# A change to a kernel

A Trainium2 kernel in raw Bass for eight cores. Each change is traced through the code before it is run; then its result is given, and at the end why.

## The inputs

From the reference program:

~~~python
D_MODEL = 1024
BATCH = 8
SEQ = 2048
DEPTH = 1
DEC_BATCH = 128
DEC_SEQ = 1
PAST_LEN = 16384
D_A = D_MODEL // 2
G_A = 4
GC_A = D_A // G_A
WINDOWS = (2, 4, 8, 16)
POOL_BUF = max(WINDOWS) - 1
D_B = D_MODEL // 2
G_B = 4
C_B = D_B // G_B
CHUNK = 128
D_IN = 2 * D_A + 3 * D_B + 2 * D_MODEL
EPS = 1e-6
def setup_inputs(seed: int = 0) -> dict:
    key = jax.random.key(seed)
    ks = jax.random.split(key, 24)
    f = jnp.float32
    nrm = lambda k, s, sc: jax.random.normal(k, s, f) * sc
    return {
        "x_prompt": nrm(ks[0], (BATCH, SEQ, D_MODEL), 1.0),
        "x_sample": nrm(ks[1], (DEC_BATCH, DEC_SEQ, D_MODEL), 1.0),
        "state_pool": nrm(ks[2], (DEPTH, DEC_BATCH, POOL_BUF, D_A), 0.6),
        "c_prompt": nrm(ks[3], (BATCH, D_MODEL), 1.0),
        "c_sample": nrm(ks[4], (DEC_BATCH, D_MODEL), 1.0),
        "w_ada": nrm(ks[5], (DEPTH, D_MODEL, 3 * D_MODEL), 0.5 * D_MODEL ** -0.5),
        "b_ada": nrm(ks[6], (DEPTH, 3 * D_MODEL), 0.02),
        "norm_gain": 1.0 + nrm(ks[7], (DEPTH, D_MODEL), 0.05),
        "w_in": nrm(ks[8], (DEPTH, D_MODEL, D_IN), D_MODEL ** -0.5),
        "pool_w": nrm(ks[9], (DEPTH, G_A, GC_A, GC_A), GC_A ** -0.5),
        "pool_b": nrm(ks[10], (DEPTH, G_A, GC_A), 0.02),
        "pool_scale": 1.0 + nrm(ks[11], (DEPTH, D_A), 0.1),
        "sgu_ln_g": 1.0 + nrm(ks[12], (DEPTH, D_B), 0.05),
        "sgu_ln_b": nrm(ks[13], (DEPTH, D_B), 0.02),
        "sgu_w": nrm(ks[14], (DEPTH, G_B, CHUNK, CHUNK), CHUNK ** -0.5),
        "sgu_b": 1.0 + nrm(ks[15], (DEPTH, G_B, CHUNK), 0.1),
        "w_branch_a": nrm(ks[16], (DEPTH, D_A, D_MODEL), D_A ** -0.5),
        "w_branch_b": nrm(ks[17], (DEPTH, D_B, D_MODEL), D_B ** -0.5),
        "w_out": nrm(ks[18], (DEPTH, D_MODEL, D_MODEL), D_MODEL ** -0.5),
        "final_gain": 1.0 + nrm(ks[19], (D_MODEL,), 0.05),
    }
~~~

## The kernel

This version passes the check below. Parts that the changes do not touch are left out, as marked.

~~~python
import numpy as np
import concourse.bass as bass
import concourse.mybir as mybir
from concourse.bass_utils import run_bass_kernel_spmd
F32, BF16 = mybir.dt.float32, mybir.dt.bfloat16
AF = mybir.ActivationFunctionType
ALU = mybir.AluOpType
D = 1024
T = 2048
NS = 16
DA = 512
DIN = 4608
PBUF = 15
EPS = 1e-6
WINDOWS = (2, 4, 8, 16)
C_A, C_GA, C_U, C_V, C_GB, C_MA, C_MB = 0, 512, 1024, 1536, 2048, 2560, 3584
NCOL = NS + T
PIECES = ((0, 414), (414, 828), (828, 1240), (1240, 1652), (1652, 2064))
PCOL = 414
SAMPLE = 16
K_SHIFT, K_SCALE, K_NG, K_PB, K_PSC, K_LNG, K_LNB, K_W00, K_INVC, K_ALL = 0, 8, 16, 24, 28, 32, 36, 40, 44, 108
NC_MOD, NC_GATE = 17, 33
SBUF_BASE = 16512
SBUF_LIMIT = 229344
O_HT = SBUF_BASE
O_XHI = O_HT + 8 * NCOL * 2
O_C = O_XHI + 8 * D * 4
O_UG = O_C + 8 * NCOL * 2
O_SGA = O_UG + 4 * NCOL * 2
O_RING = O_SGA + 4 * NCOL * 2
N_SLOT, SLOT = 7, 8192
O_CONST = O_RING + N_SLOT * SLOT
TEMP = 14464
O_TEMP = SBUF_LIMIT - TEMP
WEIGHTS = ("scale0", "scale1", "a", "shift0", "shift1", "v", "u", "gb", "ga",
           "ma0", "mb0", "bab0", "ma1", "mb1", "bab1", "gate0", "gate1", "out0", "out1")
class Count:
    def __init__(self):
        self.total, self.place = {}, {}
    def up(self, sem, key, by=1):
        self.total[sem] = self.total.get(sem, 0) + by
        self.place[sem, key] = self.total[sem]
        return by
    def at(self, sem, key):
        return self.place.get((sem, key), 1)
class Waits:
    def __init__(self, engine):
        self.engine, self.passed = engine, {}
    def wait_ge(self, sem, value):
        if self.passed.get(sem.name, 0) < value:
            self.engine.wait_ge(sem, value)
            self.passed[sem.name] = value
# ... lines 53 to 61 left out
    for half in range(2):
# ... lines 63 to 68 left out
def emit(count):
    nc = bass.Bass("TRN2", target_bir_lowering=False)
    def din(name, shape, dt=F32):
        return nc.dram_tensor(name, list(shape), dt, kind="ExternalInput").ap()
    def dout(name, shape, dt=F32):
        return nc.dram_tensor(name, list(shape), dt, kind="ExternalOutput").ap()
# ... lines 75 to 95 left out
    yp = dout("yp", [T, D])
# ... lines 97 to 101 left out
    def sb(name, shape, dt, at):
        return nc.alloc_sbuf_tensor_at(name, list(shape), dt, offset=at)
# ... lines 104 to 106 left out
    vn = sb("vn", [128, 16, 512], BF16, O_C)
    apool = sb("apool", [128, 4, NCOL], BF16, O_C + 16384)
    mergedT = sb("mergedT", [128, 8, NCOL], BF16, O_C)
# ... lines 110 to 113 left out
    x_out = ([sb(f"xlo{t}", [128, D], F32, O_HT + t * 4096) for t in range(8)] + x_in[8:16]
             + [sb("xouts", [NS, D], F32, O_SGA + 8192)])
    slot_of = {}
    for n, name in enumerate(WEIGHTS):
        at_ = O_RING + (n % N_SLOT) * SLOT
# ... lines 119 to 125 left out
    def const(name, shape, dt):
        n = {F32: 4, BF16: 2}[dt]
        for d_ in shape[1:]:
            n *= d_
        here = off[0]
        off[0] += (n + 31) // 32 * 32
        assert off[0] <= O_TEMP, (name, off[0] - O_TEMP)
        return sb(name, shape, dt, here)
# ... lines 134 to 141 left out
    hs17 = const("hs17", [128, 8, NC_MOD], BF16)
    s1 = const("s1", [128, 8, NC_MOD], F32)
    shift = const("shift", [128, 8, NC_MOD], F32)
    cT = const("cT", [128, 8, NC_GATE], BF16)
    aT = const("aT", [128, 4, 32], F32)
    nb = const("nb", [128, 17], F32)
    beta = const("beta", [128, 4], F32)
    psumT = const("psumT", [128, 4, NS], F32)
    negh = const("negh", [128, 1], F32)
    ss, rr, rstd, ss2, r2 = [const(n, [128, 17], F32) for n in ("ss", "rr", "rstd", "ss2", "r2")]
    mv = const("mv", [128, 17, 2], F32)
    st6 = [const(f"st6{i}", [128, 6], F32) for i in range(3)]
    xn = [sb(f"xn{i}", [128, D], BF16, (O_TEMP if i < 4 else O_UG) + i % 4 * 2048) for i in range(8)]
    xn_s = sb("xns", [NS, D], BF16, O_RING + 5 * SLOT)
    wa_f = sb("wa_f", [128, 8, 512], F32, O_C)
    wa_s = sb("wa_s", [128, 8, 512], BF16, O_RING + 6 * SLOT)
    vg = [sb(f"vg{i}", [128, 512], F32, O_TEMP + 8192 + i * 2048) for i in range(3)]
    cT_f = sb("cTf", [128, 8, NC_GATE], F32, O_TEMP + 12288)
    xsT = sb("xsT", [128, 8, NS], BF16, O_TEMP + 13856)
    h_mid = sb("hmid", [128, 8, NS], F32, O_TEMP + 13344)
    stg_pw = sb("stg_pw", [128, 512], F32, O_UG + 8192)
# ... lines 163 to 177 left out
    smb = [sb(f"smb{i}", [128, PCOL], BF16, O_TEMP + 2496 + i * 832) for i in range(3)]
    gate_s = sb("gate_s", [NC_GATE, D], F32, O_TEMP + 4992)
    gateB = sb("gateB", [128, D], F32, O_TEMP + 9088)
    bg = sb("bg", [NC_GATE, D], F32, O_TEMP + 9088)
    ones_g = sb("ones_g", [NC_GATE, 128], F32, O_TEMP + 13184)
    fg_bc = sb("fg_bc", [128, D], F32, O_UG)
    jk = sb("jk", [128, D], BF16, O_UG + 4096)
    w_f32 = sb("w_f32", [128, 4, D], F32, O_RING + SLOT)
    banks = [nc.alloc_psum_tensor(f"pbk{i}", [128, 512], F32) for i in range(8)]
    S = {}
    def s(name):
        if name not in S:
            S[name] = nc.alloc_semaphore(name)
        return S[name]
    up, at = count.up, count.at
# ... lines 193 to 197 left out
    w_from = {"scale0": w_ada_v[:, 0:4, D:2 * D], "scale1": w_ada_v[:, 4:8, D:2 * D],
              "shift0": w_ada_v[:, :, 0:512], "shift1": w_ada_v[:, :, 512:D],
              "gate0": w_ada_v[:, :, 2 * D:2 * D + 512], "gate1": w_ada_v[:, :, 2 * D + 512:3 * D],
              "out0": w_out_v[:, :, 0:512], "out1": w_out_v[:, :, 512:D]}
    for name, col in (("a", C_A), ("v", C_V), ("u", C_U), ("gb", C_GB), ("ga", C_GA), ("ma0", C_MA), ("ma1", C_MA + 512),
                      ("mb0", C_MB), ("mb1", C_MB + 512)):
        w_from[name] = w_in_v[:, :, col:col + 512]
# ... lines 205 to 208 left out
               (4, 2): [("gated w", 0)], (5, 2): [("gated w", 1)], (6, 2): [("gated w", 2)],
               (7, 2): [("gated w", 3), ("gated w", "load", 1)], (6, 3): [("gated w", 4)], (7, 3): [("gated w", 5)],
               (4, 4): [("gated w", 6)], (5, 4): [("gated w", 7)]}
    order = [("const", "first"), ("c",), ("W", "scale0"), ("W", "scale1"), ("const", "negh")]
    for t in (0, 1, 2, 3, SAMPLE):
        order += [("X", t), ("root", t, t + 1), ("xn", t)]
    order += [("T", 0), ("T", "s"), ("warm", 10), ("E", 0), ("E", "s"), ("mod", "scale", 0), ("wa", 0), ("mod", "scale", 1), ("wa", 1)]
    def pair(t):
        return [("root", t, t + 2), ("xn", t), ("xn", t + 1)]
    order += [("X", 4), ("X", 5)] + pair(4)
    order += [("a", 0, 0), ("X", 6), ("a", 1, 0), ("X", 7)] + pair(6) + [("W", "shift0"), ("W", "shift1"), ("W", "v")]
    order += [("a", 2, 0), ("a", 3, 0), ("T", 1), ("E", 1)]
    order += [("X", 8), ("X", 9)] + pair(8) + [("X", 10), ("X", 11)] + pair(10)
# ... lines 222 to 228 left out
        for t in range(4 * b, 4 * b + 4):
            order += [("v", t)] + ([("vn", t - 2)] if t > 1 else [])
        if b == 0:
            order += [("const", "load")]
        order += [("W", ("u", "gb", "ga", "ma0")[b])]
    order += [("W", "mb0")]
    order += [("v", SAMPLE), ("vn", 14), ("vn", 15), ("vn", SAMPLE), ("tail",)]
    steps = [("pool", g, what, half) for g in range(4) for what in ("sum", "mix") for half in range(2)]
    for g in range(4):
        for p in range(5):
            order += [("u", g, p)] + ([steps.pop(0)] if steps else [])
            if g == 3 and p < 4:
                order += [("sgu", 0, p)]
    order += [("W", "ma1"), ("sgu", "s")]
    for g in range(4):
        for p in range(5):
            order += ([("sgu", g, p)] if g and p < 4 else []) + [("gb", g, p)]
        if g == 0:
            order += [("W", "bab0"), ("W", "mb1")]
    for g in range(4):
        for p in range(5):
            order += [("ga", g, p)]
        if g == 0:
            order += [("W", "bab1")]
    assert not steps
    for half in range(2):
        if half:
            order += [("W", "gate1"), ("W", "out0"), ("W", "out1")]
        for p in range(5):
            for i in range(4 * half, 4 * half + 4):
                order += [("merge", i, p)] + between.get((i, p), [])
            if (half, p) == (0, 0):
                order += [("W", "gate0")]
    outs = [8, 9, 10, 11, 12, 13, 14, 15, SAMPLE, 0, 1, 2, 3, 4, 5, 6, 7]
    for n, t in enumerate(outs):
        order += [("out", t)] + ([("fin", outs[n - 2])] if n > 1 else []) + ([("root2", outs[n - 1])] if n > 0 else [])
    order += [("root2", outs[-1]), ("fin", outs[-2]), ("fin", outs[-1])]
    x_order = [k[1] for k in order if k[0] == "X" and k[1] < SAMPLE]
    rows = {t: 128 for t in range(16)} | {SAMPLE: NS}
    gb_order = [k[1:] for k in order if k[0] == "gb"]
    m_order = [k[1:] for k in order if k[0] == "merge"]
    v_order = [k[1] for k in order if k[0] == "v" and len(k) == 2]
    s_order = [k[1:] for k in order if k[0] == "sgu" and k[1] != "s"]
    bank_of = {}
    def columns(t):
        return slice(0, NS) if t == SAMPLE else slice(NS + t * 128, NS + (t + 1) * 128)
    def last_block(p):
        return (PIECES[p][1] - 1 - NS) // 512
    def x_rows(t):
        return xs if t == SAMPLE else xp[t * 128:(t + 1) * 128, :]
    def pe_program(e):
# ... lines 280 to 282 left out
        def bank(key, sem, by):
            j = n_bank[0] % 8
            n_bank[0] += 1
            if held[j]:
                pe.wait_ge(s(held[j][0]), at(*held[j]))
            held[j], bank_of[key] = (sem, by), banks[j]
            return banks[j]
        def wait_weights(name):
            if name == "v":
                pe.wait_ge(s(f"d_{name}_low"), 16)
            pe.wait_ge(s("d_" + name), at("d_" + name, 1))
        def wait_h(b):
            for q in range(b + 1):
                pe.wait_ge(s("rD"), at("rD", (q, 5)))
                pe.wait_ge(s("rA"), at("rA", (q, 7)))
        def feature_major(key, name, j, p, sem, by):
            bk, (c0, c1), w = bank(key, sem, by), PIECES[p], slot_of[name]
            wait_weights(name)
            for k in range(8):
                ins = e.matmul(bk[:, 0:c1 - c0], w[:, k, j * 128:(j + 1) * 128], hT[:, k, c0:c1], start=k == 0, stop=k == 7)
            ins.then_inc(s("bank"), up("bank", key))
        for stage, *at_ in order:
# ... lines 305 to 353 left out
                ins.then_inc(s("bank"), up("bank", ("a", "s")))
            elif stage == "a":
                g, b = at_
                bk = bank(("a", g, b), "a", (g, b))
                for k in range(8):
                    pe.wait_ge(s("xh"), at("xh", (b, k // 2)))
                    pe.wait_ge(s("waD" if k % 2 == 0 else "waA"), at("waD" if k % 2 == 0 else "waA", k))
                    ins = e.matmul(bk[:, :], slot_of["a"][:, k, g * 128:(g + 1) * 128], hT[:, k, NS + b * 512:NS + (b + 1) * 512],
                                   start=k == 0, stop=k == 7)
                ins.then_inc(s("bank"), up("bank", ("a", g, b)))
            elif stage == "v" and len(at_) == 2:
                for t in range(at_[0], at_[1] + 1):
                    bk = bank(("v", t), "vg", t)
# ... lines 367 to 370 left out
            elif stage == "v":
                t = at_[0]
                P = rows[t]
# ... lines 374 to 455 left out
            elif stage == "gate":
                for hh in range(2):
                    bk = bank(("gateB", hh), "gateB", hh)
                    pe.wait_ge(s("gate_s"), at("gate_s", 1))
                    pe.wait_ge(s("ones_g"), at("ones_g", 0))
                    e.matmul(bk[:, :], ones_g[32:33, :], gate_s[32:33, hh * 512:(hh + 1) * 512], start=True, stop=True).then_inc(
                        s("bank"), up("bank", ("gateB", hh)))
            elif stage == "out" and at_[0] == "rows":
                for hh in range(2):
                    bk = bank(("out", SAMPLE, hh), "gated", hh)
                    wait_weights(f"out{hh}")
                    pe.wait_ge(s("merged"), at("merged", (7, 0)))
                    for k in range(8):
                        ins = e.matmul(bk[0:NS, :], mergedT[:, k, 0:NS], slot_of[f"out{hh}"][:, k, :], start=k == 0, stop=k == 7)
                    ins.then_inc(s("bank"), up("bank", ("out", SAMPLE, hh)))
            elif stage == "out" and at_[0] != SAMPLE:
                t = at_[0]
                pe.wait_ge(s("merged"), at("merged", (7, next(p for p in range(5) if columns(t).stop <= PIECES[p][1]))))
                for hh in range(2):
                    bk = bank(("out", t, hh), "x_new", (t, hh))
                    pe.wait_ge(s("w_gated"), at("w_gated", (7, hh)))
                    for k in range(8):
                        ins = e.matmul(bk[:, :], mergedT[:, k, columns(t)], slot_of[f"out{hh}"][:, k, :], start=k == 0, stop=k == 7)
                    ins.then_inc(s("bank"), up("bank", ("out", t, hh)))
    def act_program(e):
        act = Waits(e)
        def full(key):
            act.wait_ge(s("bank"), at("bank", key))
            return bank_of[key]
        for stage, *at_ in order:
            if stage == "c":
                act.wait_ge(s("d_c"), 16)
                e.activation(cT[:, :, :], cT_f[:, :, :], AF.Silu).then_inc(s("silu_c"), up("silu_c", 0))
            elif stage == "X":
                t = at_[0]
                P = rows[t]
                act.wait_ge(s(f"d_x{t}"), 16)
                if t < SAMPLE:
                    n = x_order.index(t)
                    out = xn[n % 8]
                    if n > 7:
                        act.wait_ge(s("xT"), at("xT", x_order[n - 8]))
                    elif n > 3:
                        act.wait_ge(s("xn"), at("xn", 1))
                else:
                    out = xn_s
                e.activation(out[0:P, :], x_in[t][0:P, :], AF.Square, scale=D ** -0.5, accum_out=ss[0:P, t:t + 1]).then_inc(s("xx"), up("xx", t))
            elif stage == "wa" and at_[0] != "s":
                half = at_[0]
                act.wait_ge(s(f"d_wa{half}"), 16)
                act.wait_ge(s("s1"), at("s1", half))
                for k in (4 * half + 1, 4 * half + 3):
                    e.activation(slot_of["a"][:, k, :], wa_f[:, k, :], AF.Copy, scale=s1[:, k, 16:17]).then_inc(s("waA"), up("waA", k))
            elif stage == "R" and at_[0] != "s":
                b = at_[0]
                here = slice(NS + b * 512, NS + (b + 1) * 512)
                act.wait_ge(s("bank"), at("bank", ("a", 3, b)))
                for k in (3, 6, 7):
                    act.wait_ge(s("shift"), at("shift", k // 4))
                    e.activation(hT[:, k, here], hT[:, k, here], AF.Identity, bias=shift[:, k, 16:17], scale=s1[:, k, 16:17]).then_inc(
                        s("rA"), up("rA", (b, k)))
            elif stage == "a" and at_[0] != "s":
# ... lines 518 to 522 left out
            elif stage == "v" and len(at_) == 1:
# ... lines 524 to 526 left out
                if n > 2:
                    act.wait_ge(s("vn"), at("vn", v_order[n - 3]))
                else:
                    act.wait_ge(s("hS"), at("hS", 0))
                e.activation(vg[n % 3][0:P, :], bk[0:P, :], AF.Gelu).then_inc(s("vg"), up("vg", t))
            elif stage == "vn":
                t = at_[0]
                P, n = rows[t], v_order.index(t)
                if t == 0:
                    act.wait_ge(s("waD"), at("waD", 6))
                    act.wait_ge(s("wa_s"), at("wa_s", 1))
                out = vn_s[:, :] if t == SAMPLE else vn[:, t, :]
                act.wait_ge(s("rstd"), at("rstd", t))
                act.wait_ge(s("nb"), at("nb", t))
                e.activation(out, vg[n % 3][0:P, :], AF.Identity, bias=nb[0:P, t:t + 1], scale=rstd[0:P, t:t + 1]).then_inc(s("vn"), up("vn", t))
            elif stage == "tail":
                bk = full("aT")
                e.activation(a_rows[:, :], bk[0:32, :], AF.Copy).then_inc(s("a_rows"), up("a_rows", 0))
            elif stage == "u":
                g, p = at_
# ... lines 547 to 566 left out
            elif stage == "merge":
# ... lines 568 to 570 left out
                if n > 2:
                    act.wait_ge(s("merged"), at("merged", m_order[n - 3]))
                else:
                    act.wait_ge(s("us"), at("us", (3, 3)))
                    act.wait_ge(s("us_s"), at("us_s", 0))
                e.activation(sma[n % 3][:, 0:w], bk[:, 0:w], AF.Sigmoid).then_inc(s("sma"), up("sma", (i, p)))
                bk = full(("mb", i, p))
                e.activation(smb[n % 3][:, 0:w], bk[:, 0:w], AF.Sigmoid).then_inc(s("smb"), up("smb", (i, p)))
            elif stage == "out" and at_[0] != "rows":
                t = at_[0]
                P = rows[t]
                act.wait_ge(s("x_new"), at("x_new", (t, 1)))
                if t != 8:
                    act.wait_ge(s("yy"), at("yy", outs[outs.index(t) - 1]))
                e.activation(jk[0:P, :], x_out[t][0:P, :], AF.Square, scale=D ** -0.5, accum_out=ss2[0:P, t:t + 1]).then_inc(s("yy"), up("yy", t))
    def dve_program(e):
        dve = Waits(e)
        def full(key):
            dve.wait_ge(s("bank"), at("bank", key))
            return bank_of[key]
        def add(out, x, y):
            return e.scalar_tensor_tensor(out, x, 1.0, y, ALU.mult, ALU.add)
        def pool_step(g, what, half):
# ... lines 594 to 615 left out
                dve.wait_ge(s("aT"), at("aT", 0))
                ins = e.scalar_tensor_tensor(apool[:, g, 0:NS], aT[:, g, 0:NS], 1.0 - w, psumT[:, g, :], ALU.mult, ALU.add)
            ins.then_inc(s("pooled"), up("pooled", (g, half)))
        for stage, *at_ in order:
            if stage == "const" and at_[0] == "first":
                e.memset(apool[:, :, 0:NS], 0.0)
                dve.wait_ge(s("d_ident"), 16)
                e.tensor_copy(ident_b[:, :], ident_f[:, :]).then_inc(s("ident_b"), up("ident_b", 0))
            elif stage == "xn":
                t = at_[0]
                P = rows[t]
                dve.wait_ge(s("rr"), at("rr", t))
                out = xn_s if t == SAMPLE else xn[x_order.index(t) % 8]
                e.tensor_scalar(out[0:P, :], x_in[t][0:P, :], rr[0:P, t:t + 1], None, ALU.mult).then_inc(s("xn"), up("xn", t))
            elif stage == "mod":
                which, half = at_
# ... lines 632 to 637 left out
                if which == "scale":
                    e.tensor_tensor(s1[:, ks, :], view, wide(bias), ALU.add).then_inc(s("scale"), up("scale", half))
                    dve.wait_ge(s("scale"), at("scale", half))
                    e.scalar_tensor_tensor(s1[:, ks, :], s1[:, ks, :], 1.0, wide(K_NG + 4 * half), ALU.add, ALU.mult).then_inc(
                        s("s1"), up("s1", half))
                else:
                    e.tensor_tensor(shift[:, ks, :], view, wide(bias), ALU.add).then_inc(s("shift"), up("shift", half))
            elif stage == "wa" and at_[0] != "s":
                half = at_[0]
                dve.wait_ge(s(f"d_wa{half}"), 16)
                dve.wait_ge(s("s1"), at("s1", half))
                for k in (4 * half, 4 * half + 2):
                    e.tensor_scalar(slot_of["a"][:, k, :], wa_f[:, k, :], s1[:, k, 16:17], None, ALU.mult).then_inc(s("waD"), up("waD", k))
            elif stage == "E" and at_[0] == "s":
                dve.wait_ge(s("xT"), at("xT", SAMPLE))
                view = bank_of["T", "s"][:, :].bitcast(BF16)[:, 0:8 * NS].rearrange("p (k c) -> p k c", c=NS)
                e.tensor_copy(xsT[:, :, :], view).then_inc(s("xsT"), up("xsT", 0))
            elif stage == "R" and at_[0] == "s":
                dve.wait_ge(s("shift"), at("shift", 1))
                dve.wait_ge(s("xsT"), at("xsT", 0))
                e.tensor_tensor(h_mid[:, :, :], xsT[:, :, :], s1[:, :, 0:NS], ALU.mult).then_inc(s("h_mid"), up("h_mid", 0))
                e.tensor_copy(hs17[:, :, NS:NC_MOD], shift[:, :, NS:NC_MOD]).then_inc(s("hs17"), up("hs17", 0))
                dve.wait_ge(s("h_mid"), at("h_mid", 0))
# ... lines 661 to 773 left out
                    e.tensor_tensor(gate_s[:, half], bk[0:NC_GATE, :], bg[:, half], ALU.add).then_inc(s("gate_s"), up("gate_s", hh))
# ... lines 775 to 778 left out
            elif stage == "gated w" and at_[0] != "load":
# ... lines 780 to 783 left out
                for hh in range(2):
                    half = slice(hh * 512, (hh + 1) * 512)
                    e.tensor_tensor(slot_of[f"out{hh}"][:, k, :], w_f32[:, k % 4, half], gateB[:, half], ALU.mult).then_inc(
                        s("w_gated"), up("w_gated", (k, hh)))
            elif stage == "out" and at_[0] == "rows":
                for hh in range(2):
                    half = slice(hh * 512, (hh + 1) * 512)
                    bk = full(("out", SAMPLE, hh))
                    dve.wait_ge(s("gate_s"), at("gate_s", 1))
                    e.tensor_tensor(gate_s[0:NS, half], bk[0:NS, :], gate_s[0:NS, half], ALU.mult).then_inc(s("gated"), up("gated", hh))
            elif stage == "out":
                t = at_[0]
                if t < 8 or t == SAMPLE:
                    dve.wait_ge(s(f"d_xr{t}"), 16)
                if t == SAMPLE:
                    add(x_out[t][:, :], x_out[t][:, :], gate_s[0:NS, :]).then_inc(s("x_new"), up("x_new", (t, 1)))
                else:
                    for hh in range(2):
                        half = slice(hh * 512, (hh + 1) * 512)
                        bk = full(("out", t, hh))
                        e.tensor_tensor(x_out[t][:, half], bk[:, :], x_out[t][:, half], ALU.add).then_inc(s("x_new"), up("x_new", (t, hh)))
            elif stage == "fin":
                t = at_[0]
                P = rows[t]
                dve.wait_ge(s("r2"), at("r2", t))
                dve.wait_ge(s("d_fg"), 16)
                e.scalar_tensor_tensor(x_out[t][0:P, :], x_out[t][0:P, :], r2[0:P, t:t + 1], fg_bc[0:P, :], ALU.mult, ALU.mult).then_inc(
                    s("y"), up("y", t))
    def pool_program(e):
        pool = Waits(e)
        def root(inv, mean, P, sem, keys):
            e.tensor_scalar(inv, mean, EPS, 1.0, ALU.add, ALU.mult).then_inc(s("eps"), up("eps", (sem, keys[-1])))
            pool.wait_ge(s("eps"), at("eps", (sem, keys[-1])))
            ins = e.tensor_tensor(inv, inv, negh[0:P, :].to_broadcast([P, len(keys)]), ALU.pow)
            ins.then_inc(s(sem), up(sem, keys[-1]))
            for key in keys[:-1]:
                count.place[sem, key] = count.place[sem, keys[-1]]
        for stage, *at_ in order:
            if stage == "W":
# ... lines 823 to 837 left out
                elif name == "v":
                    low = f"d_{name}_low"
                    e.dma_start(out=slot_of[name][:, 0:4, :], in_=w_from[name][:, 0:4, :]).then_inc(s(low), up(low, 1, 16))
                    e.dma_start(out=slot_of[name][:, 4:8, :], in_=w_from[name][:, 4:8, :]).then_inc(s("d_" + name), up("d_" + name, 1, 16))
                else:
                    e.dma_start(out=slot_of[name][:, :, :], in_=w_from[name]).then_inc(s("d_" + name), up("d_" + name, 1, 16))
            elif stage == "const" and at_[0] == "negh":
                e.memset(negh[:, :], -0.5).then_inc(s("negh"), up("negh", 0))
                pool.wait_ge(s("negh"), at("negh", 0))
            elif stage == "wa" and at_[0] == "s":
                pool.wait_ge(s("xn"), at("xn", 15))
                for half in range(2):
                    pool.wait_ge(s(f"d_wa{half}"), 16)
                    ks = slice(4 * half, 4 * half + 4)
                    e.tensor_copy(wa_s[:, ks, :], wa_f[:, ks, :]).then_inc(s("wa_s"), up("wa_s", half))
            elif stage == "root":
                t0, t1 = at_
                pool.wait_ge(s("xx"), at("xx", t1 - 1))
                root(rr[0:rows[t0], t0:t1], ss[0:rows[t0], t0:t1], rows[t0], "rr", list(range(t0, t1)))
            elif stage == "v" and len(at_) == 1:
                t = at_[0]
                pool.wait_ge(s("ve"), at("ve", t))
                inv = rstd[0:rows[t], t:t + 1]
                e.tensor_tensor(inv, inv, negh[0:rows[t], :], ALU.pow).then_inc(s("rstd"), up("rstd", t))
                pool.wait_ge(s("rstd"), at("rstd", t))
                e.tensor_scalar(nb[0:rows[t], t:t + 1], mv[0:rows[t], t, 0:1], inv, -1.0, ALU.mult, ALU.mult).then_inc(s("nb"), up("nb", t))
            elif stage == "gb":
# ... lines 865 to 868 left out
                pool.wait_ge(s("us_s"), at("us_s", 0))
                e.tensor_tensor(ug[:, g, c0:c1], ug[:, g, c0:c1], sgb[gb_order.index((g, p)) % 3][:, 0:c1 - c0], ALU.mult).then_inc(
                    s("yb"), up("yb", (g, p)))
            elif stage == "merge":
                i, p = at_
                c0, c1 = PIECES[p]
                n = m_order.index((i, p)) % 3
                pool.wait_ge(s("t1"), at("t1", (i, p)))
                pool.wait_ge(s("t2"), at("t2", (i, p)))
                e.tensor_tensor(mergedT[:, i, c0:c1], sma[n][:, 0:c1 - c0], smb[n][:, 0:c1 - c0], ALU.add).then_inc(
                    s("merged"), up("merged", (i, p)))
            elif stage == "root2":
                t = at_[0]
                pool.wait_ge(s("yy"), at("yy", t))
                root(r2[0:rows[t], t:t + 1], ss2[0:rows[t], t:t + 1], rows[t], "r2", [t])
    def sp_program(e):
        sp = Waits(e)
        for stage, *at_ in order:
            if stage == "X":
                t = at_[0]
                e.dma_start(out=x_in[t][0:rows[t], :], in_=x_rows(t)).then_inc(s(f"d_x{t}"), up(f"d_x{t}", 0, 16))
                if t == 0:
                    e.dma_start(out=ident_f[:, :], in_=k_ident).then_inc(s("d_ident"), up("d_ident", 0, 16))
                elif t == 1:
                    e.dma_start(out=cT_f[:, :, :], in_=cT_l.rearrange("p (k c) -> p k c", c=NC_GATE)).then_inc(s("d_c"), up("d_c", 0, 16))
                elif t == SAMPLE:
                    e.dma_start(out=small[:, :], in_=small_l).then_inc(s("d_small"), up("d_small", 0, 16))
                    for half in range(2):
                        ks = slice(4 * half, 4 * half + 4)
                        e.dma_start(out=wa_f[:, ks, :], in_=w_from["a"][:, ks, :]).then_inc(s(f"d_wa{half}"), up(f"d_wa{half}", 0, 16))
            elif stage == "const" and at_[0] == "load":
                sp.wait_ge(s("d_v"), at("d_v", 1))
                sp.wait_ge(s("xn"), at("xn", 3))
                e.dma_start(out=stg_sw[:, :, :], in_=swt_l.rearrange("p (g t) -> p g t", t=128)).then_inc(s("d_sw"), up("d_sw", 0, 16))
                e.dma_start(out=stg_tril[:, :, :], in_=k_tril.rearrange("p (o t) -> p o t", o=1)).then_inc(s("d_sw"), up("d_sw", 1, 16))
                e.dma_start(out=stg_pw[:, :], in_=pw_l).then_inc(s("d_pw"), up("d_pw", 0, 16))
# ... lines 905 to 924 left out
            elif stage == "gated w" and at_[0] == "load":
                r = at_[1]
                if r == 0:
                    sp.wait_ge(s("bank"), at("bank", ("gate", 1)))
                else:
                    sp.wait_ge(s("w_gated"), at("w_gated", (3, 1)))
                e.dma_start(out=w_f32[:, :, :], in_=w_out_v[:, 4 * r:4 * r + 4, :]).then_inc(s("d_wf"), up("d_wf", r, 16))
            elif stage == "merge" and at_ == [3, 1]:
                sp.wait_ge(s("bank"), at("bank", ("ma", 0, 1)))
                sp.wait_ge(s("d_nv"), 32)
                e.dma_start(out=bg[:, :], in_=bg_row.partition_broadcast(NC_GATE)).then_inc(s("d_bg"), up("d_bg", 0, 16))
            elif stage == "out" and at_[0] == 8:
                sp.wait_ge(s("bank"), at("bank", ("bb", 7, 4)))
                e.dma_start(out=fg_bc[:, :], in_=fg_row.partition_broadcast(128)).then_inc(s("d_fg"), up("d_fg", 0, 16))
                for t in (SAMPLE, 0, 1, 2, 3, 4, 5, 6, 7):
                    e.dma_start(out=x_out[t][0:rows[t], :], in_=x_rows(t)).then_inc(s(f"d_xr{t}"), up(f"d_xr{t}", 0, 16))
            elif stage == "fin":
                t = at_[0]
                sp.wait_ge(s("y"), at("y", t))
                out = ys if t == SAMPLE else yp[t * 128:(t + 1) * 128, :]
                e.dma_start(out=out, in_=x_out[t][0:rows[t], :]).then_inc(s(f"d_y{t}"), up(f"d_y{t}", 0, 16))
        for t in outs:
            sp.wait_ge(s(f"d_y{t}"), 16)
        sp.wait_ge(s("d_arows"), 32)
        sp.wait_ge(s("d_nps"), 16)
        sp.wait_ge(s("d_nv"), 32)
    with nc.Block() as block:
        block.tensor(pe_program)
        block.scalar(act_program)
        block.vector(dve_program)
# ... lines 955 to 957 left out
def build():
    count = Count()
    emit(count)
    count.total = {}
    return emit(count)
# ... lines 963 to 1003 left out
_NC = None
def kernel(**inputs):
    global _NC
    if _NC is None:
        _NC = build()
# ... lines 1009 to 1019 left out
~~~

## The check

Each version is built for the chip and then run in the instruction-level simulator with its race detector on. The run must end, and the outputs must be finite and agree with the reference within bounds. A version can fail by a data race, a semaphore race, a deadlock, NaN or inf, wrong values, a read of memory that it has not written, or a refusal by the build. The simulator fills memory that was never written with NaN and refuses most reads of bytes that still belong to an earlier tile.

## Change 1, to the kernel above

~~~diff
--- before.py
+++ after.py
@@ -145,6 +145,8 @@
     cT = const("cT", [128, 8, NC_GATE], BF16)
     aT = const("aT", [128, 4, 32], F32)
     nb = const("nb", [128, 17], F32)
+    ss3 = const("ss3", [128, 1], F32)
+    eps_t = const("eps_t", [128, 1], F32)
     beta = const("beta", [128, 4], F32)
     psumT = const("psumT", [128, 4, NS], F32)
     negh = const("negh", [128, 1], F32)
@@ -153,7 +155,7 @@
     st6 = [const(f"st6{i}", [128, 6], F32) for i in range(3)]
     xn = [sb(f"xn{i}", [128, D], BF16, (O_TEMP if i < 4 else O_UG) + i % 4 * 2048) for i in range(8)]
     xn_s = sb("xns", [NS, D], BF16, O_RING + 5 * SLOT)
-    wa_f = sb("wa_f", [128, 8, 512], F32, O_C)
+    wa_f = [sb(f"wa_f{i}", [128, 8, 256], F32, O_C + i * 8192) for i in range(2)]
     wa_s = sb("wa_s", [128, 8, 512], BF16, O_RING + 6 * SLOT)
     vg = [sb(f"vg{i}", [128, 512], F32, O_TEMP + 8192 + i * 2048) for i in range(3)]
     cT_f = sb("cTf", [128, 8, NC_GATE], F32, O_TEMP + 12288)
@@ -181,6 +183,7 @@
     bg = sb("bg", [NC_GATE, D], F32, O_TEMP + 9088)
     ones_g = sb("ones_g", [NC_GATE, 128], F32, O_TEMP + 13184)
     fg_bc = sb("fg_bc", [128, D], F32, O_UG)
+    xg = [sb(f"xg{i}", [128, D], F32, O_UG + 8192 + i * 4096) for i in range(2)]
     jk = sb("jk", [128, D], BF16, O_UG + 4096)
     w_f32 = sb("w_f32", [128, 4, D], F32, O_RING + SLOT)
     banks = [nc.alloc_psum_tensor(f"pbk{i}", [128, 512], F32) for i in range(8)]
@@ -232,11 +235,11 @@
             order += [("const", "load")]
         order += [("W", ("u", "gb", "ga", "ma0")[b])]
     order += [("W", "mb0")]
-    order += [("v", SAMPLE), ("vn", 14), ("vn", 15), ("vn", SAMPLE), ("tail",)]
+    order += [("v", SAMPLE), ("vn", 14), ("tail",), ("vn", 15), ("vn", SAMPLE)]
     steps = [("pool", g, what, half) for g in range(4) for what in ("sum", "mix") for half in range(2)]
     for g in range(4):
         for p in range(5):
-            order += [("u", g, p)] + ([steps.pop(0)] if steps else [])
+            order += [("u", g, p)] + ([steps.pop(0)] if len(steps) > 4 else [])
             if g == 3 and p < 4:
                 order += [("sgu", 0, p)]
     order += [("W", "ma1"), ("sgu", "s")]
@@ -244,12 +247,12 @@
         for p in range(5):
             order += ([("sgu", g, p)] if g and p < 4 else []) + [("gb", g, p)]
         if g == 0:
-            order += [("W", "bab0"), ("W", "mb1")]
+            order += [("W", "mb1")]
     for g in range(4):
         for p in range(5):
-            order += [("ga", g, p)]
+            order += [("ga", g, p)] + ([steps.pop(0)] if steps else [])
         if g == 0:
-            order += [("W", "bab1")]
+            order += [("W", "bab0"), ("W", "bab1")]
     assert not steps
     for half in range(2):
         if half:
@@ -261,8 +264,14 @@
                 order += [("W", "gate0")]
     outs = [8, 9, 10, 11, 12, 13, 14, 15, SAMPLE, 0, 1, 2, 3, 4, 5, 6, 7]
     for n, t in enumerate(outs):
-        order += [("out", t)] + ([("fin", outs[n - 2])] if n > 1 else []) + ([("root2", outs[n - 1])] if n > 0 else [])
-    order += [("root2", outs[-1]), ("fin", outs[-2]), ("fin", outs[-1])]
+        before = [("root2", outs[n - 1]), ("fin", outs[n - 1])] if n else []
+        if t == outs[-1]:
+            order += before + [("out", t, 0), ("out", t, 1)]
+        elif t == SAMPLE:
+            order += before + [("out", t, 1)]
+        else:
+            order += [("out", t, 0)] + before + [("out", t, 1)]
+    order += [("root2", outs[-1]), ("fin", outs[-1])]
     x_order = [k[1] for k in order if k[0] == "X" and k[1] < SAMPLE]
     rows = {t: 128 for t in range(16)} | {SAMPLE: NS}
     gb_order = [k[1:] for k in order if k[0] == "gb"]
@@ -357,7 +366,7 @@
                 bk = bank(("a", g, b), "a", (g, b))
                 for k in range(8):
                     pe.wait_ge(s("xh"), at("xh", (b, k // 2)))
-                    pe.wait_ge(s("waD" if k % 2 == 0 else "waA"), at("waD" if k % 2 == 0 else "waA", k))
+                    pe.wait_ge(s("waD" if k % 2 == 0 else "waA"), at("waD" if k % 2 == 0 else "waA", (g // 2, k)))
                     ins = e.matmul(bk[:, :], slot_of["a"][:, k, g * 128:(g + 1) * 128], hT[:, k, NS + b * 512:NS + (b + 1) * 512],
                                    start=k == 0, stop=k == 7)
                 ins.then_inc(s("bank"), up("bank", ("a", g, b)))
@@ -469,14 +478,13 @@
                         ins = e.matmul(bk[0:NS, :], mergedT[:, k, 0:NS], slot_of[f"out{hh}"][:, k, :], start=k == 0, stop=k == 7)
                     ins.then_inc(s("bank"), up("bank", ("out", SAMPLE, hh)))
             elif stage == "out" and at_[0] != SAMPLE:
-                t = at_[0]
+                t, hh = at_
                 pe.wait_ge(s("merged"), at("merged", (7, next(p for p in range(5) if columns(t).stop <= PIECES[p][1]))))
-                for hh in range(2):
-                    bk = bank(("out", t, hh), "x_new", (t, hh))
-                    pe.wait_ge(s("w_gated"), at("w_gated", (7, hh)))
-                    for k in range(8):
-                        ins = e.matmul(bk[:, :], mergedT[:, k, columns(t)], slot_of[f"out{hh}"][:, k, :], start=k == 0, stop=k == 7)
-                    ins.then_inc(s("bank"), up("bank", ("out", t, hh)))
+                bk = bank(("out", t, hh), "x_new", (t, hh))
+                pe.wait_ge(s("w_gated"), at("w_gated", (7, hh)))
+                for k in range(8):
+                    ins = e.matmul(bk[:, :], mergedT[:, k, columns(t)], slot_of[f"out{hh}"][:, k, :], start=k == 0, stop=k == 7)
+                ins.then_inc(s("bank"), up("bank", ("out", t, hh)))
     def act_program(e):
         act = Waits(e)
         def full(key):
@@ -503,9 +511,10 @@
             elif stage == "wa" and at_[0] != "s":
                 half = at_[0]
                 act.wait_ge(s(f"d_wa{half}"), 16)
-                act.wait_ge(s("s1"), at("s1", half))
-                for k in (4 * half + 1, 4 * half + 3):
-                    e.activation(slot_of["a"][:, k, :], wa_f[:, k, :], AF.Copy, scale=s1[:, k, 16:17]).then_inc(s("waA"), up("waA", k))
+                for k in (1, 3, 5, 7):
+                    act.wait_ge(s("s1"), at("s1", k // 4))
+                    e.activation(slot_of["a"][:, k, 256 * half:256 * half + 256], wa_f[half][:, k, :], AF.Copy, scale=s1[:, k, 16:17]).then_inc(
+                        s("waA"), up("waA", (half, k)))
             elif stage == "R" and at_[0] != "s":
                 b = at_[0]
                 here = slice(NS + b * 512, NS + (b + 1) * 512)
@@ -533,7 +542,7 @@
                 t = at_[0]
                 P, n = rows[t], v_order.index(t)
                 if t == 0:
-                    act.wait_ge(s("waD"), at("waD", 6))
+                    act.wait_ge(s("waD"), at("waD", (1, 6)))
                     act.wait_ge(s("wa_s"), at("wa_s", 1))
                 out = vn_s[:, :] if t == SAMPLE else vn[:, t, :]
                 act.wait_ge(s("rstd"), at("rstd", t))
@@ -577,12 +586,37 @@
                 bk = full(("mb", i, p))
                 e.activation(smb[n % 3][:, 0:w], bk[:, 0:w], AF.Sigmoid).then_inc(s("smb"), up("smb", (i, p)))
             elif stage == "out" and at_[0] != "rows":
-                t = at_[0]
-                P = rows[t]
-                act.wait_ge(s("x_new"), at("x_new", (t, 1)))
-                if t != 8:
-                    act.wait_ge(s("yy"), at("yy", outs[outs.index(t) - 1]))
-                e.activation(jk[0:P, :], x_out[t][0:P, :], AF.Square, scale=D ** -0.5, accum_out=ss2[0:P, t:t + 1]).then_inc(s("yy"), up("yy", t))
+                t, hh = at_
+                P, last = rows[t], t == outs[-1]
+                act.wait_ge(s("eps_t"), at("eps_t", 0))
+                if last:
+                    half = slice(hh * 512, (hh + 1) * 512)
+                    act.wait_ge(s("x_new"), at("x_new", (t, hh)))
+                    e.activation(jk[:, half], x_out[t][:, half], AF.Square, scale=D ** -0.5,
+                                 accum_out=ss2[:, t:t + 1] if hh else ss3[:, :]).then_inc(s("yy"), up("yy", (t, hh)))
+                    act.wait_ge(s("yy"), at("yy", (t, hh)))
+                    if hh == 0:
+                        e.activation(ss3[:, :], ss3[:, :], AF.Identity, bias=eps_t[:, :]).then_inc(s("ss3"), up("ss3", 0))
+                        act.wait_ge(s("ss3"), at("ss3", 0))
+                elif hh == 1:
+                    act.wait_ge(s("x_new"), at("x_new", (t, 1)))
+                    e.activation(jk[0:P, :], x_out[t][0:P, :], AF.Square, scale=D ** -0.5, accum_out=ss2[0:P, t:t + 1]).then_inc(
+                        s("yy"), up("yy", (t, 1)))
+                    act.wait_ge(s("yy"), at("yy", (t, 1)))
+                if hh == 1:
+                    e.activation(r2[0:P, t:t + 1], ss2[0:P, t:t + 1], AF.Sqrt, bias=ss3[:, :] if last else eps_t[0:P, :]).then_inc(
+                        s("sqrt"), up("sqrt", t))
+            elif stage == "fin":
+                t = at_[0]
+                P, last = rows[t], t == outs[-1]
+                half = slice(512 if last else 0, D)
+                act.wait_ge(s("r2"), at("r2", t))
+                act.wait_ge(s("xg"), at("xg", (t, 1)))
+                e.activation(x_out[t][0:P, half], xg[outs.index(t) % 2][0:P, half], AF.Copy, scale=r2[0:P, t:t + 1]).then_inc(
+                    s("y"), up("y", t))
+                if last:
+                    act.wait_ge(s("y"), at("y", t))
+                    e.dma_start(out=yp[t * 128:(t + 1) * 128, half], in_=x_out[t][:, half]).then_inc(s("d_y_right"), up("d_y_right", t, 16))
     def dve_program(e):
         dve = Waits(e)
         def full(key):
@@ -619,6 +653,7 @@
         for stage, *at_ in order:
             if stage == "const" and at_[0] == "first":
                 e.memset(apool[:, :, 0:NS], 0.0)
+                e.memset(eps_t[:, :], EPS).then_inc(s("eps_t"), up("eps_t", 0))
                 dve.wait_ge(s("d_ident"), 16)
                 e.tensor_copy(ident_b[:, :], ident_f[:, :]).then_inc(s("ident_b"), up("ident_b", 0))
             elif stage == "xn":
@@ -645,9 +680,10 @@
             elif stage == "wa" and at_[0] != "s":
                 half = at_[0]
                 dve.wait_ge(s(f"d_wa{half}"), 16)
-                dve.wait_ge(s("s1"), at("s1", half))
-                for k in (4 * half, 4 * half + 2):
-                    e.tensor_scalar(slot_of["a"][:, k, :], wa_f[:, k, :], s1[:, k, 16:17], None, ALU.mult).then_inc(s("waD"), up("waD", k))
+                for k in (0, 2, 4, 6):
+                    dve.wait_ge(s("s1"), at("s1", k // 4))
+                    e.tensor_scalar(slot_of["a"][:, k, 256 * half:256 * half + 256], wa_f[half][:, k, :], s1[:, k, 16:17], None, ALU.mult).then_inc(
+                        s("waD"), up("waD", (half, k)))
             elif stage == "E" and at_[0] == "s":
                 dve.wait_ge(s("xT"), at("xT", SAMPLE))
                 view = bank_of["T", "s"][:, :].bitcast(BF16)[:, 0:8 * NS].rearrange("p (k c) -> p k c", c=NS)
@@ -792,23 +828,32 @@
                     dve.wait_ge(s("gate_s"), at("gate_s", 1))
                     e.tensor_tensor(gate_s[0:NS, half], bk[0:NS, :], gate_s[0:NS, half], ALU.mult).then_inc(s("gated"), up("gated", hh))
             elif stage == "out":
-                t = at_[0]
+                t, hh = at_
+                n, P = outs.index(t), rows[t]
+                half = slice(0, D) if t == SAMPLE else slice(hh * 512, (hh + 1) * 512)
                 if t < 8 or t == SAMPLE:
                     dve.wait_ge(s(f"d_xr{t}"), 16)
                 if t == SAMPLE:
-                    add(x_out[t][:, :], x_out[t][:, :], gate_s[0:NS, :]).then_inc(s("x_new"), up("x_new", (t, 1)))
+                    ins = add(x_out[t][:, :], x_out[t][:, :], gate_s[0:NS, :])
                 else:
-                    for hh in range(2):
-                        half = slice(hh * 512, (hh + 1) * 512)
-                        bk = full(("out", t, hh))
-                        e.tensor_tensor(x_out[t][:, half], bk[:, :], x_out[t][:, half], ALU.add).then_inc(s("x_new"), up("x_new", (t, hh)))
-            elif stage == "fin":
+                    bk = full(("out", t, hh))
+                    ins = e.tensor_tensor(x_out[t][:, half], bk[:, :], x_out[t][:, half], ALU.add)
+                ins.then_inc(s("x_new"), up("x_new", (t, hh)))
+                dve.wait_ge(s("d_fg"), 16)
+                dve.wait_ge(s("x_new"), at("x_new", (t, hh)))
+                if n > 1:
+                    dve.wait_ge(s("y"), at("y", outs[n - 2]))
+                e.tensor_tensor(xg[n % 2][0:P, half], x_out[t][0:P, half], fg_bc[0:P, half], ALU.mult).then_inc(s("xg"), up("xg", (t, hh)))
+            elif stage == "root2":
                 t = at_[0]
                 P = rows[t]
+                dve.wait_ge(s("sqrt"), at("sqrt", t))
+                e.reciprocal(r2[0:P, t:t + 1], r2[0:P, t:t + 1]).then_inc(s("r2"), up("r2", t))
+            elif stage == "fin" and at_[0] == outs[-1]:
+                t = at_[0]
                 dve.wait_ge(s("r2"), at("r2", t))
-                dve.wait_ge(s("d_fg"), 16)
-                e.scalar_tensor_tensor(x_out[t][0:P, :], x_out[t][0:P, :], r2[0:P, t:t + 1], fg_bc[0:P, :], ALU.mult, ALU.mult).then_inc(
-                    s("y"), up("y", t))
+                e.tensor_scalar(x_out[t][:, 0:512], xg[outs.index(t) % 2][:, 0:512], r2[:, t:t + 1], None, ALU.mult).then_inc(
+                    s("y_left"), up("y_left", t))
     def pool_program(e):
         pool = Waits(e)
         def root(inv, mean, P, sem, keys):
@@ -848,8 +893,7 @@
                 pool.wait_ge(s("xn"), at("xn", 15))
                 for half in range(2):
                     pool.wait_ge(s(f"d_wa{half}"), 16)
-                    ks = slice(4 * half, 4 * half + 4)
-                    e.tensor_copy(wa_s[:, ks, :], wa_f[:, ks, :]).then_inc(s("wa_s"), up("wa_s", half))
+                    e.tensor_copy(wa_s[:, :, 256 * half:256 * half + 256], wa_f[half][:, :, :]).then_inc(s("wa_s"), up("wa_s", half))
             elif stage == "root":
                 t0, t1 = at_
                 pool.wait_ge(s("xx"), at("xx", t1 - 1))
@@ -877,10 +921,6 @@
                 pool.wait_ge(s("t2"), at("t2", (i, p)))
                 e.tensor_tensor(mergedT[:, i, c0:c1], sma[n][:, 0:c1 - c0], smb[n][:, 0:c1 - c0], ALU.add).then_inc(
                     s("merged"), up("merged", (i, p)))
-            elif stage == "root2":
-                t = at_[0]
-                pool.wait_ge(s("yy"), at("yy", t))
-                root(r2[0:rows[t], t:t + 1], ss2[0:rows[t], t:t + 1], rows[t], "r2", [t])
     def sp_program(e):
         sp = Waits(e)
         for stage, *at_ in order:
@@ -894,8 +934,8 @@
                 elif t == SAMPLE:
                     e.dma_start(out=small[:, :], in_=small_l).then_inc(s("d_small"), up("d_small", 0, 16))
                     for half in range(2):
-                        ks = slice(4 * half, 4 * half + 4)
-                        e.dma_start(out=wa_f[:, ks, :], in_=w_from["a"][:, ks, :]).then_inc(s(f"d_wa{half}"), up(f"d_wa{half}", 0, 16))
+                        e.dma_start(out=wa_f[half][:, :, :], in_=w_from["a"][:, :, 256 * half:256 * half + 256]).then_inc(
+                            s(f"d_wa{half}"), up(f"d_wa{half}", 0, 16))
             elif stage == "const" and at_[0] == "load":
                 sp.wait_ge(s("d_v"), at("d_v", 1))
                 sp.wait_ge(s("xn"), at("xn", 3))
@@ -933,18 +973,23 @@
                 sp.wait_ge(s("bank"), at("bank", ("ma", 0, 1)))
                 sp.wait_ge(s("d_nv"), 32)
                 e.dma_start(out=bg[:, :], in_=bg_row.partition_broadcast(NC_GATE)).then_inc(s("d_bg"), up("d_bg", 0, 16))
-            elif stage == "out" and at_[0] == 8:
+            elif stage == "out" and at_ == [8, 0]:
                 sp.wait_ge(s("bank"), at("bank", ("bb", 7, 4)))
                 e.dma_start(out=fg_bc[:, :], in_=fg_row.partition_broadcast(128)).then_inc(s("d_fg"), up("d_fg", 0, 16))
                 for t in (SAMPLE, 0, 1, 2, 3, 4, 5, 6, 7):
                     e.dma_start(out=x_out[t][0:rows[t], :], in_=x_rows(t)).then_inc(s(f"d_xr{t}"), up(f"d_xr{t}", 0, 16))
             elif stage == "fin":
                 t = at_[0]
-                sp.wait_ge(s("y"), at("y", t))
                 out = ys if t == SAMPLE else yp[t * 128:(t + 1) * 128, :]
-                e.dma_start(out=out, in_=x_out[t][0:rows[t], :]).then_inc(s(f"d_y{t}"), up(f"d_y{t}", 0, 16))
+                if t == outs[-1]:
+                    sp.wait_ge(s("y_left"), at("y_left", t))
+                    e.dma_start(out=out[:, 0:512], in_=x_out[t][:, 0:512]).then_inc(s(f"d_y{t}"), up(f"d_y{t}", 0, 16))
+                else:
+                    sp.wait_ge(s("y"), at("y", t))
+                    e.dma_start(out=out, in_=x_out[t][0:rows[t], :]).then_inc(s(f"d_y{t}"), up(f"d_y{t}", 0, 16))
         for t in outs:
             sp.wait_ge(s(f"d_y{t}"), 16)
+        sp.wait_ge(s("d_y_right"), 16)
         sp.wait_ge(s("d_arows"), 32)
         sp.wait_ge(s("d_nps"), 16)
         sp.wait_ge(s("d_nv"), 32)
~~~

### Trace

1. The hunks, in order.
- Constants `ss3` and `eps_t`, [128,1] F32, 32 bytes each.
- `wa_f` becomes two tiles [128,8,256] F32 at `O_C` and `O_C + 8192`.
- `xg`: two [128,1024] F32 tiles at `O_UG + 8192` and `O_UG + 12288`.
- Order: "tail" moves before `("vn", 15)`; the last four pool steps move into the "ga" loop; "bab0" moves in the weight ring order.
- Order of the output phase: "out" is split by half, with `root2` and `fin` of the previous tile between.
- PE: wait keys `(g // 2, k)` on `waD`/`waA`; "out" does one half per stage.
- ACT: "wa" runs k = 1,3,5,7 on a 256-column half; `vn` wait key `(1, 6)`; Square, Sqrt and the final scale, with a DMA from the ACT queue.
- DVE: `eps_t` memset; "wa" runs k = 0,2,4,6; `xg` multiply, reciprocal, left half of the last tile.
- Pool: `wa_s` copy by columns; `root2` removed.
- SP: two column loads of `wa_f`; trigger `[8, 0]`; last tile stored in halves.

2. Space. `xg` ends at `O_UG + 16384`, and the UG region is 4*2064*2 = 16512 bytes, so it fits beside `fg_bc` (0 to 4096) and `jk` (4096 to 6144). The two `wa_f` tiles cover the same 16384 bytes as the old one. The constants grow by 64 bytes; part of `_consts` is left out, so that total cannot be formed.

3. `wa_f` loads. SP writes `wa_f[half]` from `w_from["a"][:, :, 256 * half:256 * half + 256]`, shape [128,8,256] on both sides, on `d_wa0` and `d_wa1`. Readers wait for 16 on the semaphore of their own half. Are the written columns of `slot_of["a"]` those that PE reads? For g = 0,1 the columns are 0 to 255, with key half 0; for g = 2,3 they are 256 to 511, with half 1. `(g // 2, k)` matches.

4. The scaling itself. Each half now runs over all eight k, so it needs `s1` for k up to 7. The DVE lines are `for k in (0, 2, 4, 6):` and `dve.wait_ge(s("s1"), at("s1", k // 4))`. The only printed increments of `s1` are in the DVE "mod" stage: `s("s1"), up("s1", half)`. So key 0 is count 1 and key 1 is count 2 in the second emit.

Which stage comes first? The order line, untouched by the diff, reads `("mod", "scale", 0), ("wa", 0), ("mod", "scale", 1), ("wa", 1)`.

5. The DVE queue by hand.
- `("mod", "scale", 0)`: adds the bias, waits on `scale`, writes `s1[:, 0:4, :]`, and `s1` becomes 1.
- `("wa", 0)`: waits for `d_wa0` at 16. k = 0 waits for `s1 >= 1`, met, and issues; k = 2 has the same wait, already passed. k = 4 waits on `at("s1", 1)`, which is 2. `Waits` has passed 1 only, so `wait_ge(s1, 2)` is emitted.
- `("mod", "scale", 1)`, whose `scalar_tensor_tensor` would raise `s1` to 2, stands behind that wait in the same DVE program.

The big-picture page of the Trainium skill gives each engine its own instruction stream and program counter, so a wait in the DVE stream holds what follows it in that stream.

6. Could anything release the wait? The first emit, where `at` returns 1 for unknown places, is only for counting; `build` returns the second emit, where the value is 2. Could another engine raise `s1`? ACT only waits on it. No printed line elsewhere increments it, and the one write of the upper half of `s1` is the blocked stage. Could the order be rearranged later? Lines 222 to 228 of the order are left out, but they follow a printed list built by `+=`; the printed sequence remains as it is. The wait never ends.

7. ACT at the same place. `("wa", 0)` issues k = 1 and 3, then waits for `s1 >= 2` at k = 5. That alone would be harmless if DVE went on; here it also stops. PE stops at group "a" of g = 0, b = 0, which needs `waD` at `(0, 4)`, the third increment, while only two arrive. The whole program stalls, and SP's final waits on `d_y` are never met.

8. Output phase, for the other places. `xg` first write: DVE waits for `d_fg` at 16, and SP issues that load after `bank ("bb", 7, 4)`, so PE's reads of `ug` are past. Reuse of `xg[n % 2]`: tile n waits for `y` of `outs[n - 2]`, which ACT raises after reading `xg`. For n = 2 that is `y` of tile 8, raised in ACT's `fin` during n = 1, which needs only `r2` and `xg (8, 1)`, both earlier on DVE. No cycle there.

9. Middle trip, n = 8, SAMPLE: `before`, then `("out", 16, 1)`. DVE takes `half = slice(0, D)`, P = 16, raises `x_new (16, 1)`, waits on it, writes `xg[0]`. PE skips SAMPLE. ACT's Square uses 16 rows. Shapes agree.

10. Last trip, tile 7, n = 16. ACT squares the left half into `ss3`, waits on `yy`, adds `eps_t` in place, waits on `ss3`, squares the right into `ss2`, waits, then Sqrt with `bias=ss3`. That is sqrt of both sums plus EPS, once. DVE takes the reciprocal after `sqrt`. DVE scales the left, ACT the right; the ACT DMA follows its own `y` wait, and SP waits on `d_y_right`. A plain DMA from the ACT queue is HWDGE, per the DMA page of the Trainium skill.

11. `eps_t` is set by DVE at "const first", and ACT waits on it before use. The `root2` waits on Pool left with the block; `r2` is now raised only by DVE, with waits keyed by tile. The moved pool steps and "bab0" rest partly on left-out lines of `pool_step`, `pool_program` and `act_program`, so they are not settled here; they lie after the stall in any case.

12. Weighing. The output phase holds together as printed. The split of `wa_f` by columns, however, makes `("wa", 0)` need both halves of `s1` while the order still places the second "scale" stage after it on the same engine. The block is met early and on every schedule, independent of timing. The forecast is a hang: DVE waits for an increment that only its own later instruction makes.

Verdict before the run: it deadlocks (chance of passing: 2 in 100).

### Result

The version deadlocked.

~~~text
DeadlockException: Deadlock detected!
simulate(): machine quiescent with 5 timeline(s) still parked — deadlock:
  Core 0: DVE waits for an instruction of its own.
  Core 0: DVE is stuck at I-3728 (EventSemaphore, just before kernel.py:685): s1 (Sem111) is 1 and must be >= 2. DVE I-3734 (TensorScalarPtr, kernel.py:676) would add 1, but comes 6 instructions after this wait, on the same engine.
  Core 0: SP is stuck at I-4945 (EventSemaphore, just before kernel.py:942): d_v (Sem121) is 0 and must be >= 16. PL I-4630 (DMACopy, kernel.py:886) would add 16, but comes 12 instructions after I-4618, where PL is stuck.
  Core 0: PL is stuck at I-4618 (EventSemaphore, just before kernel.py:860): xx (Sem166) is 5 and must be >= 7. ACT I-3044 (Activation, kernel.py:510) would add 1, but comes 10 instructions after I-3034, where ACT is stuck; 11 more instructions would add to it.
  Core 0: PE is stuck at I-310 (EventSemaphore, just before kernel.py:370): waD (Sem108) is 2 and must be >= 3. DVE I-3729 (TensorScalarPtr, kernel.py:685) would add 1, but comes 1 instruction after I-3728, where DVE is stuck; 5 more instructions would add to it.
  Core 0: ACT is stuck at I-3034 (EventSemaphore, just before kernel.py:516): s1 (Sem111) is 1 and must be >= 2. DVE I-3734 (TensorScalarPtr, kernel.py:676) would add 1, but comes 6 instructions after I-3728, where DVE is stuck.
~~~

## Trying a fix

Steps 4 to 6 found this fault: DVE is stuck with s1 at 1, needing 2, and its own TensorScalarPtr at line 676 comes 6 instructions later. The repair must place ("mod", "scale", 1) before ("wa", 0), since each column half reads all eight k.

~~~diff
--- before.py
+++ after.py
@@ -216,5 +216,5 @@
     for t in (0, 1, 2, 3, SAMPLE):
         order += [("X", t), ("root", t, t + 1), ("xn", t)]
-    order += [("T", 0), ("T", "s"), ("warm", 10), ("E", 0), ("E", "s"), ("mod", "scale", 0), ("wa", 0), ("mod", "scale", 1), ("wa", 1)]
+    order += [("T", 0), ("T", "s"), ("warm", 10), ("E", 0), ("E", "s"), ("mod", "scale", 0), ("mod", "scale", 1), ("wa", 0), ("wa", 1)]
     def pair(t):
         return [("root", t, t + 2), ("xn", t), ("xn", t + 1)]
~~~

Both increments of s1 now precede every wait for 2 in the DVE stream, so waD reaches 8 and PE, ACT, Pool and SP can follow. No space or count changes. The remaining risk is a second fault that the hang hid: the moved tail, pool steps and bab0 rest on left-out lines. The output phase holds as printed, which makes a pass more likely than not. Chance of passing: 77 in 100.

The patched version passed the check.

The run confirms the repair in the simulator; the patched version was not run on a chip. It cures the fault and adds no wait. It gives up one overlap: DVE can no longer scale k = 0 and 2 of the first column half before `("mod", "scale", 1)`, while ACT may still begin on `s1` at 1. No other printed place needs mending. The moved tail, pool steps and "bab0" passed only together with the rest, so no run proves them singly.

## Why change 1 failed

The deciding rule comes from the code and the message: a wait cannot be met by an instruction behind it in its own stream. In the earlier kernel each half read only its own four k, which protected the old order. The Trainium skill's page on hangs lists an unsatisfiable set of semaphore waits as a cause, so a chip would hang too (not run).

The trace in hindsight. The forecast was right, by the right cause. Step 5 decided it, and step 7's count for `waD` agrees with the message.

Step 6 rested on left-out order lines, reasonably, since they follow the printed list. Step 2 names a `_consts` that no printed line has; the tiles are placed by `const`, and lines 134 to 141, beside its calls, are left out. It could not form the constants' total, and step 11 left the moved pool steps and "bab0" unsettled. The failing version was built, so its constants met `assert off[0] <= O_TEMP`, which settles step 2. Its run stopped before the places of step 11; the patched version keeps these edits, so its pass settles them as far as the check reaches.

To carry over. When a load or scaling loop is re-split along another axis, so that its first part needs every part of an earlier result, check that every producing instruction stands before the wait for it where one engine both produces and waits. Where another engine waits, check that no producing instruction depends on something behind that wait.
